# A change to a kernel

A Trainium2 kernel in raw Bass. Each change is traced through the code before it is run; then its result is given, and at the end why.

## The inputs

From the reference program:

~~~python
D_MODEL = 1024
BATCH = 1
SEQ = 512
DEPTH = 2
PLE_DIM = 256
EPS = 1e-6
BLOCK = 128
SB_HEADS = 8
SB_DIM = 64
SB_WIDTH = SB_HEADS * SB_DIM
HG_HEADS = 4
HG_DK = 128
HG_DV = 128
HG_QK = HG_HEADS * HG_DK
HG_V = HG_HEADS * HG_DV
HG_CHUNK = 64
AB_SPLITS = [SB_WIDTH] * 3 + [HG_QK] * 2 + [HG_V] * 2
AB_IN = sum(AB_SPLITS)
AB_OUT = SB_WIDTH + HG_V
SW_HEADS = 16
SW_KV_HEADS = 4
SW_DIM = 64
SW_GROUP = SW_HEADS // SW_KV_HEADS
WINDOW = 128
C_IN = (SW_HEADS + 2 * SW_KV_HEADS) * SW_DIM
C_OUT = SW_HEADS * SW_DIM
N_BUCKETS = 32
MAX_DISTANCE = 128
D_FF = 2816
CONV_W = 3
N_EVEN = (DEPTH + 1) // 2
N_ODD = DEPTH // 2
DEPTH_2 = 1
CHUNK = 64
Q_BLOCK = 128
DIFF_HEADS = 8
DIFF_DH = 64
DIFF_W = DIFF_HEADS * 2 * DIFF_DH
CH_HEADS = 8
CH_DH = 64
CH_W = CH_HEADS * CH_DH
CH_LEFT = 8
REL_CLIP = 128
PEER_HEADS = 8
PEER_NKEYS = 128
PEER_NEXP = PEER_NKEYS * PEER_NKEYS
PEER_DKEY = 128
PEER_TOPK = 16
PEER_BLOCK = 128
IN_COLS = sum(IN_SIZES)
_drawn_inputs = setup_inputs
def setup_inputs(seed=0):
    out = dict(first_inputs(seed))
    for name, value in second_inputs(seed + 1).items():
        if name != "x":
            out[name + "_2"] = value
    return out
def setup_inputs(seed=0):
    import zlib
    import numpy as np
    out = dict(_drawn_inputs(seed))
    spreads = {}
    factors = {'mix_norm': 3.307,
     'hg_out_norm': 5.742,
     'q_norm': 8.0,
     'k_norm': 8.0,
     'sinks': 8.0,
     'ffn_norm': 3.113,
     'ffn_conv_b': 3.078,
     'ple_norm': 8.0,
     'norm1_w_2': 6.333,
     'b_gate_2': 8.0,
     'diff_lq1_2': 8.0,
     'diff_lk1_2': 5.402,
     'diff_lq2_2': 4.599,
     'diff_lk2_2': 3.41,
     'diff_subln_w_2': 8.0,
     'chunk_rel_bias_2': 8.0,
     'norm2_w_2': 8.0,
     'peer_wq_2': 6.434,
     'peer_keys_2': 6.447,
     'peer_u_2': 7.09,
     'peer_v_2': 6.433,
     'final_norm_w_2': 2.782}
    for name, (base, spread) in spreads.items():
        noise = np.random.default_rng([zlib.crc32(name.encode()), seed]).standard_normal(out[name].shape)
        drawn = base * np.exp(spread * noise) if base else spread * noise
        out[name] = __import__('jax').numpy.asarray(drawn.astype(out[name].dtype))
    for name, factor in factors.items():
        out[name] = (out[name] * factor).astype(out[name].dtype)
    return out
~~~

## The kernel

This version passes the check below. Parts that the changes do not touch are left out, as marked.

~~~python
import math
from contextlib import ExitStack, contextmanager
import numpy as np
import concourse.bass as bass
import concourse.mybir as mybir
F32 = mybir.dt.float32
F32R = mybir.dt.float32r
U32 = mybir.dt.uint32
I32 = mybir.dt.int32
ACT = mybir.ActivationFunctionType
ALU = mybir.AluOpType
AX = mybir.AxisListType
P = 128
TOKENS = 512
BLOCKS = TOKENS // P
DENSE_BLOCKS = BLOCKS - 1
DENSE = DENSE_BLOCKS * P
D_MODEL = 1024
D_TILES = D_MODEL // P
# ... lines 20 to 36 left out
PEER_HEADS, PEER_KEYS, TOPK = 8, 128, 16
# ... lines 38 to 47 left out
    at, out = 0, {}
    for name, width in widths.items():
# ... lines 50 to 60 left out
    row, col = np.arange(P)[:, None], np.arange(P)[None, :]
# ... lines 62 to 89 left out
    def __init__(self, memory, tiles, low=None):
        self.memory, self.tiles = memory, tiles
# ... lines 92 to 102 left out
def cut(ap, start, size):
    return ap[:, bass.ds(start, size)]
# ... lines 105 to 119 left out
def split_product(k, out, left, right, start, stop):
    for n, (a, b) in enumerate(((0, 0), (1, 0), (0, 1))):
        last = k.nc.tensor.matmul(out, left[a], right[b], start=start and n == 0, stop=stop and n == 2,
                                  skip_group_check=True)
        if n == 0:
            begun = last
    return begun, last
class Core:
# ... lines 128 to 148 left out
        self.x_high, self.x_low, self.squared, self.summed, self.inverted = (
            self.sem(s) for s in ("operand_high", "operand_low", "squared", "squares_summed", "norm_inverted"))
# ... lines 151 to 157 left out
    def scope(self, at=None):
        before = self.pointer
        if at is not None:
            self.pointer = at
        yield
        self.pointer = before
    def take(self, columns, dtype=F32):
        self.named += 1
        at = self.arena + self.pointer
        self.pointer += (4 * columns + 31) // 32 * 32
        return self.nc.alloc_sbuf_tensor_at(f"memory_{self.named}", [P, columns], dtype, offset=at)[:, :]
# ... lines 169 to 171 left out
        before = self.counts.get(name, 0)
        self.counts[name] = before + count
        return before
    def sem(self, name):
        if self.period is None:
            return self.ctx.enter_context(self.nc.semaphore(name))
        self.period_sems.append(self.period.enter_context(self.nc.semaphore(name)))
        return self.period_sems[-1]
    def lasting(self, name):
        if name not in self.kept:
            self.kept[name] = self.ctx.enter_context(self.nc.semaphore(name))
        return self.kept[name]
# ... lines 184 to 187 left out
        stages, before = [], []
# ... lines 189 to 196 left out
        for period, _ in before:
# ... lines 198 to 208 left out
    def const(self, name):
        at, width = CONST_AT[name]
        return self.consts[:, at:at + width]
    def column(self, name, index=None):
        at, width = COLUMN_AT[name]
# ... lines 214 to 217 left out
        at = place * 2 * SLOT + n * P
# ... lines 219 to 242 left out
        self.memory = k.banks[:, index, :]
        self.before = k.users.get(index)
# ... lines 245 to 259 left out
        self.memory, self.before, self.free = k.banks[:, index, :], k.users.get(index), free
# ... lines 261 to 265 left out
    def __init__(self, k, memory, tiles, low=None):
        super().__init__(memory, tiles, low)
        self.k = k
        self.made_before = k.reserve("operand", tiles)
# ... lines 270 to 277 left out
    for kk in range(ktiles):
        if awaited:
            operand.await_tile(pe, kk)
        begun, last = split_product(k, bank.memory, weight(k, pe, first + kk), operand(kk), kk == 0, kk == ktiles - 1)
# ... lines 282 to 286 left out
    for n, kk in tiles:
        at = first + n * D_TILES + kk
# ... lines 289 to 292 left out
        begun, last = split_product(k, banks[n].memory, weight(k, pe, at), operand(kk), kk == 0, kk == D_TILES - 1)
# ... lines 294 to 298 left out
    def __init__(self, k, gain, memory, common, by_token=False):
        self.k, self.gain, self.memory, self.by_token = k, gain, memory, by_token
# ... lines 301 to 314 left out
        k.nc.scalar.activation(self.out.high(n), h, ACT.Copy, scale=k.column(self.gain, n)).then_inc(k.x_high, 1)
# ... lines 316 to 334 left out
        k.nc.tensor.matmul(self.sum_bank.memory, k.const("ones"), self.total, start=True,
                           stop=True).then_inc(k.filled, 1)
# ... lines 337 to 345 left out
        k.nc.scalar.activation(self.deviation, self.sum_bank.memory, ACT.Sqrt, bias=k.const("eps"),
                               scale=1.0 / D_MODEL).then_inc(k.freed["scalar"], 1)
# ... lines 348 to 361 left out
        self.work = [k.take(512) for _ in range(4)]
        self.rstd = k.take(512)
        self.embedding = k.take(PLE_TILES * 512)
        with k.scope(at=SMALL_AT):
# ... lines 366 to 374 left out
    with k.scope(at=B_AT):
# ... lines 376 to 405 left out
def normed_heads(k, normed, tiles, evacuate, parts, width, value_of, meet=False):
# ... lines 407 to 565 left out
    before = layer * D_TILES
# ... lines 567 to 630 left out
        with k.scope(at=X_AT + 16 * KB):
# ... lines 632 to 635 left out
        self.bank = Bank(self.k, "vector")
# ... lines 637 to 677 left out
    GROUPS = ((0, 512), (512, 512), (1024, 256))
# ... lines 679 to 682 left out
    def units(count, dtype=F32):
        return [k.take(512, dtype) for _ in range(count)]
    with k.scope(at=X_AT):
        values_b, values_a = units(BLOCKS), units(BLOCKS)
        part, softplus, behind_0, behind_1, odd_queries = (k.take(n) for n in (1280, 1280, 256, 128, 512))
    with k.scope(at=B_AT):
        queries_a, keys_a, queries_b, keep, decay, forget = (units(4) for _ in range(6))
        k_turned, to_end, from_start, states = units(4)
    gathered, gated, squares, silu_gate = k_turned, to_end, from_start, decay
    difference, scores = forget[0:2], forget[2:4]
    q_part, k_part = common.work[0:2], common.work[2:4]
    with k.scope(at=B_AT):
        stick_high, head_low, head_high, stick_low = (units(4, F32R) for _ in range(4))
    masks, weights = common.embedding, part
    with k.scope(at=SMALL_AT + 64):
# ... lines 698 to 711 left out
    (scored, absolute, exp_neg, log1p, summed, exponents, weighted, applied, half_high, half_low) = (
        k.sem("stick_" + s) for s in ("scored", "absolute", "exp_neg", "log1p", "softplus", "exponents", "weights",
                                      "applied", "half_high", "half_low"))
# ... lines 715 to 731 left out
    for t, count in enumerate(counts):
# ... lines 733 to 754 left out
        for kind, i, level in cross_uses(t):
# ... lines 756 to 769 left out
        at = BAND_AT[j]
# ... lines 771 to 781 left out
        mm = k.nc.tensor.matmul
# ... lines 783 to 847 left out
                    last = k.nc.tensor.transpose(bank[:, t], to_end[:, t], k.const("ident"))
# ... lines 849 to 877 left out
                last = k.nc.tensor.transpose(out_bank.memory[:, t], gathered[:, t], k.const("ident"))
# ... lines 879 to 938 left out
        for kk in range(D_TILES):
# ... lines 940 to 956 left out
        work = products()
# ... lines 958 to 980 left out
        for _ in work:
# ... lines 982 to 1009 left out
                v_.tensor_tensor_scan(decay[n][:, t], k.const("ones"), forget[n][:, t], 0.0, ALU.mult,
                                      ALU.add).then_inc(scanned, 1)
# ... lines 1012 to 1122 left out
        for n, buffer in enumerate(q_part + k_part):
# ... lines 1124 to 1139 left out
        for buffer in scores:
# ... lines 1141 to 1302 left out
        self.memory, self.at = k.take(count), 0
# ... lines 1304 to 1306 left out
def window_layer(k, common, normed, after_norm):
    STEPS, LAST, PAIRS, BAND = 32, 35, SW_HEADS // 2, 2 * P + 1
    with k.scope(at=X_AT):
# ... lines 1310 to 1312 left out
        turned = [k.take(512) for _ in range(3)]
    with k.scope(at=0):
        probs = [k.take(2 * BAND) for _ in range(3)]
    with k.scope(at=B_AT):
# ... lines 1317 to 1319 left out
    with k.scope(at=B_AT):
# ... lines 1321 to 1323 left out
    with k.scope(at=SMALL_AT + 64):
# ... lines 1325 to 1327 left out
     turned_up, copied, attended, squared, rooted, inverted) = (
# ... lines 1329 to 1353 left out
    score_banks = [Held(k, 2 + f, (biased, 2 * STEPS - 1 + f)) for f in range(2)]
# ... lines 1355 to 1373 left out
        mm = k.nc.tensor.matmul
# ... lines 1375 to 1425 left out
                    last = k.nc.tensor.transpose(cut(bank, f * 256 + at, P), cut(buffer(t, f), at, P), k.const("ident"))
# ... lines 1427 to 1484 left out
        work = products()
# ... lines 1486 to 1500 left out
        for _ in work:
# ... lines 1502 to 1680 left out
def branches(k, common, normed, after_norm):
    DIFF_STEPS, STEPS, LAST = 32, 48, 53
    with k.scope(at=X_AT):
# ... lines 1684 to 1689 left out
        gathered = [k.take(512) for _ in range(2)]
        third_turned = k.take(512)
    with k.scope(at=X_AT):
# ... lines 1693 to 1697 left out
    with k.scope(at=gate_at):
        merged_high = k.take(8 * 512, F32R)
    with k.scope(at=low_at):
        merged = Operand(k, merged_high, 8, k.take(8 * 512, F32R))
    with k.scope(at=SMALL_AT + 64):
        columns = Columns(k, 67)
    even, odd = common.work[0:3], [common.work[3], odd_buffer]
    turned = [cut(common.embedding, n * 512, 512) for n in range(2)] + [third_turned]
    bias = [cut(table, 1024 + n * 512, 512) for n in range(2)]
    shift, total, inverse, ratio, squares_sum, spread, factor, minus = (
        columns(n) for n in (4, 16, 8, 2, 8, 8, 8, 5))
# ... lines 1709 to 1746 left out
    score_banks = [Held(k, 2 + f, (biased, 2 * STEPS - 1 + f)) for f in range(2)]
# ... lines 1748 to 1751 left out
    last = [(Bank(k, "vector"), Bank(k, None, (gated_c, n + 1)), Bank(k, None, (k.x_low, merged.made_before + n + 1)))
            for n in range(D_TILES)]
# ... lines 1754 to 1880 left out
    def vector(dve):
# ... lines 1882 to 1905 left out
        def biased_scores(t, f):
# ... lines 1907 to 1911 left out
            v.tensor_tensor_reduce(out=buffer(t, f), in0=score_banks[f].memory[:, 0:(t % 4 + 1) * P], in1=bias_of(t, f),
                                   scale=1.0, scalar=3e38, op0=ALU.add, op1=ALU.min,
                                   accum_out=shift_of(t, f)).then_inc(biased, 1)
# ... lines 1915 to 1924 left out
        def evacuate_dense(n):
            out, scale = dense_place(n)
# ... lines 1927 to 1929 left out
        def size(group):
# ... lines 1931 to 2012 left out
    def scalar(act):
        a = k.nc.scalar
        def make_bias(head):
            if head >= 2:
                act.wait_ge(biased, 8 * (head - 1))
            a.activation(bias[head % 2], k.const("distance"), ACT.Copy,
                         scale=cut(k.const("slopes"), head, 1)).then_inc(bias_made, 1)
# ... lines 2020 to 2027 left out
        def exponent(t, f):
            act.wait_ge(biased, 2 * t + f + 1)
            a.activation(buffer(t, f), buffer(t, f), ACT.Exp, bias=shift_of(t, f), scale=-1.0,
                         accum_out=total_of(t, f)).then_inc(exped, 1)
# ... lines 2032 to 2045 left out
        def high(group):
            operand, n = (out_d, group) if group < 8 else (out_c, group - 8)
            act.wait_ge(turned_up, turn_uses[group] + 1)
            a.activation(operand.high(n), turn_banks[turn_uses[group] % 2].memory, ACT.Copy,
                         scale=k.column("subln", 0) if group < 8 else 1.0).then_inc(k.x_high, 1)
# ... lines 2051 to 2095 left out
def expert_layer(k, common, normed):
    SLOTS, UNITS = PEER_KEYS // 2, 2 * PEER_KEYS
# ... lines 2098 to 2119 stand in the diff
        hn = Operand(k, k.take(2 * D_TILES * TOKENS, F32R), D_TILES)
    key_table = common.embedding
    with k.scope(at=X_AT):
        scores = [k.take(lists * P), k.take(lists * P)]
        sums = [k.take(PEER_HEADS * TOPK * TOPK) for _ in range(2)]
# ... lines 2125 to 2131 stand in the diff
        row_col, row_col_f, chosen = k.take(2 * P), k.take(2 * P), k.take(3 * P)
        match = k.take(PEER_HEADS * TOPK * TOPK)
# ... lines 2134 to 2136 left out
    with k.scope(at=scratch_at):
        hots = [k.take(2 * BATCH * P) for _ in range(DEPTH)]
        expert_f, expert, share_of, hid, applied = (k.take(P) for _ in range(5))
        result_sums, deviation, rstd, spare = k.take(2 * BLOCKS), k.take(2 * BLOCKS), k.take(BLOCKS), k.take(8)
        gathered = [k.take(D_MODEL) for _ in range(2)]
# ... lines 2142 to 2151 left out
    with k.scope(at=B_AT):
        of_block = [k.take(D_MODEL) for _ in range(BLOCKS)]
    with k.scope(at=HN_AT):
        parts = [k.take(D_MODEL) for _ in range(2 * BLOCKS)]
    with k.scope(at=HN_AT):
        gain_row, results, last_result = k.take(D_MODEL), [k.take(D_MODEL) for _ in range(2)], k.take(D_MODEL)
    with k.scope(at=HN_AT + 16 * KB):
# ... lines 2159 to 2181 stand in the diff
        return cut(operand, n * DENSE, DENSE)
# ... lines 2183 to 2191 stand in the diff
            homes.append(LATE[(i - TAIL_FREE) % len(LATE)])
    uses, before = [], []
    for i, home in enumerate(homes):
        uses.append(homes[:i + 1].count(home))
        before.append(max([j for j in range(i) if homes[j] == home], default=None))
    (keys_in, normalised, scored, copied, order, exp_in, exp_out, chosen_ready, turned_up, emptied, activated, hot,
     weighted, made, matrix_copied, iota_placed, multiplied, high_made, ready, used, out_filled, gain_in, result_summed,
     result_sized, result_rooted, result_inverted, result_made, unit_begun, unit_high, residual_turned, residual_kept,
     tokens_turned, indexed, eaten, weighed, applied_made, scaled) = (k.lasting("experts_" + s) for s in (
         "keys_in", "normalised", "scored", "scores_copied", "order", "to_exp", "exped", "chosen", "turned", "emptied",
         "activated", "hot", "weighted", "made", "matrix_copied", "iota_placed", "multiplied", "high_made", "ready",
         "used", "out_filled", "gain_in", "result_summed", "result_sized", "result_rooted", "result_inverted",
         "result_made", "unit_begun", "unit_high", "residual_turned", "residual_kept", "tokens_turned", "indexed",
# ... lines 2205 to 2210 stand in the diff
    results_out = [k.lasting(f"experts_results_out_{n}") for n in range(2)]
    row_in = [k.lasting(f"experts_row_in_{n}") for n in range(len(gathered))]
# ... lines 2213 to 2219 left out
    score_banks = [Held(k, n, (matrix_copied, batches - 1 + n)) for n in range(2)]
# ... lines 2221 to 2227 left out
    tokens = k.banks[:, 6:8, :].rearrange("p b n -> p (b n)")
# ... lines 2229 to 2299 left out
    def tensor(pe):
        mm = k.nc.tensor.matmul
        def score(r, s):
# ... lines 2303 to 2317 left out
            last.then_inc(scored, 1)
        def turn_residual():
            for bank in token_banks:
                bank.await_free(pe)
            for n in range(D_TILES):
                last = mm(tokens[:, n * P:(n + 1) * P], cut(k.h, n * TOKENS + DENSE, P), k.const("ident"), start=True,
                          stop=True, skip_group_check=True)
            last.then_inc(residual_turned, 1)
        def turn_tokens():
# ... lines 2327 to 2333 stand in the diff
            bank = hidden_banks[n]
            bank.await_free(pe)
            unit_begins(pe, n)
# ... lines 2337 to 2353 stand in the diff
            last.then_inc(turned_up, 1)
        def matrix(g):
# ... lines 2356 to 2359 left out
            if g >= 2:
# ... lines 2361 to 2366 stand in the diff
                          start=True, stop=True, skip_group_check=True)
# ... lines 2368 to 2376 left out
        for n in range(PEER_KEYS):
            if n == 2:
                turn_tokens()
            for r in range(1, BLOCKS):
                if n in (SCORE_AT[r], SCORE_AT[r] + 1):
# ... lines 2382 to 2387 stand in the diff
        for b in range(DENSE_BLOCKS):
            for half in range(2):
                bank = out_banks[2 * b + half]
                bank.await_free(pe)
                for n in range(4):
                    mm(bank.memory[:, n * P:(n + 1) * P],
                       cut(k.h, (4 * half + n) * TOKENS + b * P, P), k.const("ident"), start=n == 0, stop=False,
                       skip_group_check=True)
# ... lines 2396 to 2402 left out
        for e in range(PEER_KEYS - 2):
            unit_begins(pe, PEER_KEYS + e)
            pe.wait_ge(ready, e + 1)
            for b in range(DENSE_BLOCKS):
                for half in range(2):
                    begun, last = apply(e, b, half)
# ... lines 2409 to 2414 left out
        for b in range(DENSE_BLOCKS):
            for half in range(2):
                begun, _ = apply(PEER_KEYS - 2, b, half)
                if b == 0 and half == 0:
                    release_unit(begun, UNITS - 2)
                _, last = apply(PEER_KEYS - 1, b, half)
# ... lines 2421 to 2434 stand in the diff
                v.tensor_tensor(applied, applied, share_of, ALU.mult).then_inc(applied_made, 1)
                dve.wait_ge(applied_made, 1)
            dve.wait_ge(eaten, i)
            v.scalar_tensor_tensor(out=tokens, in0=row, scalar=cut(applied, j, 1), in1=tokens if j else residual,
                                   op0=ALU.mult, op1=ALU.add).then_inc(eaten, 1)
    def vector(dve):
        v = k.nc.vector
# ... lines 2442 to 2449 stand in the diff
                dve.wait_ge(k.x_low, hn.made_before + n - 1)
            v.scalar_tensor_tensor(out=y, in0=cut(k.h, n * 512, 512), scalar=k.column(normed.gain, n), in1=common.rstd,
# ... lines 2452 to 2468 stand in the diff
                def of(memory, n, size):
                    return memory[:, n * size:(n + 1) * size]
                for n in range(count):
# ... lines 2472 to 2504 left out
            for s in range(2):
# ... lines 2506 to 2510 left out
                then(v.tensor_reduce(chosen[:, s * P:(s + 1) * P], match.rearrange("p (n c) -> p n c", c=TOPK), AX.X,
                                     ALU.add))
            if sparse_block:
# ... lines 2514 to 2523 stand in the diff
            v.tensor_tensor(share.rearrange("p (h r) -> p h r", h=PEER_HEADS), exps,
                            inverse.unsqueeze(2).broadcast_to(by_head), ALU.mult).then_inc(chosen_ready, 1)
# ... lines 2526 to 2556 left out
        def gated_low(e):
            dve.wait_ge(high_made, e + 1)
            v.tensor_tensor(operand_low(e % 4), gated[e % 2], operand_high(e % 4).bitcast(F32),
                            ALU.subtract).then_inc(ready, 1)
        def value_low(unit):
# ... lines 2562 to 2564 left out
            dve.wait_ge(unit_high, unit + 1)
            v.tensor_tensor(low, raw, high.bitcast(F32), ALU.subtract).then_inc(k.weights_ready[place], PIECES // 2)
        normed.vector_invert(dve)
        for n in range(D_TILES):
            query_banks[n].await_filled(dve)
            v.tensor_tensor(queries.rearrange("p (b h t) -> p h b t", b=BLOCKS, h=PEER_HEADS)[:, n],
                            by_block(query_banks[n].memory), by_block(common.rstd), ALU.mult).then_inc(k.freed["vector"], 1)
            normalise(n)
            if n:
# ... lines 2574 to 2581 stand in the diff
            one_hot(g)
            consume(len(share(IN_MATRIX, g, batches)))
# ... lines 2584 to 2586 left out
        for e in range(PEER_KEYS):
            gate(e)
            if e:
                gated_low(e - 1)
                if by_vector(PEER_KEYS + e - 1):
                    value_low(PEER_KEYS + e - 1)
            consume(max(0, planned(PEER_KEYS + e + 1) - sparse_done[0]))
# ... lines 2594 to 2604 stand in the diff
            dve.wait_ge(result_summed, 2 * n + 2)
            v.tensor_tensor(deviation[:, n:n + 1], result_sums[:, 2 * n:2 * n + 1], result_sums[:, 2 * n + 1:2 * n + 2],
                            ALU.add).then_inc(result_sized, 1)
# ... lines 2608 to 2622 left out
    def scalar(act):
# ... lines 2624 to 2633 left out
        def copy_scores(r, s):
            act.wait_ge(scored, 2 * r + s + 1)
            if r and s == 0:
                act.wait_ge(order, first_steps[r - 1] + 2)
            for n in range(2):
                a.activation(scores[0][:, (2 * s + n) * 512:(2 * s + n + 1) * 512], score_banks[n].memory,
                             ACT.Copy).then_inc(copied, 1)
        def keep_residual():
            act.wait_ge(residual_turned, 1)
            act.wait_ge(k.x_low, hn.made_before + D_TILES)
            for n in range(2):
                a.activation(residual[:, n * 512:(n + 1) * 512], token_banks[n].memory, ACT.Copy).then_inc(residual_kept, 1)
        def activate(n):
            bank, buffer = hidden_banks[n], buffers[n // 2 % 2]
# ... lines 2648 to 2661 stand in the diff
        def copy_matrix(g):
            portion = g // per_portion
# ... lines 2664 to 2668 left out
            a.activation(by_key[:, :, at:at + BATCH],
                         score_banks[g % 2].memory.rearrange("p (n t) -> p n t", t=BATCH),
                         ACT.Copy).then_inc(matrix_copied, 1)
# ... lines 2672 to 2675 left out
        def scale_rows(g):
            act.wait_ge(hot, g + 1)
            for t in range(BATCH):
                row = cut(hots[g % DEPTH], t * P, P)
                a.activation(row, row, ACT.Copy, scale=cut(turned, 2 * DENSE + g * BATCH + t, 1)).then_inc(scaled, 1)
        act.dma_start(key_table, k.dram["peer_keys"]).then_inc(keys_in, 16)
# ... lines 2682 to 2688 stand in the diff
        copy_scores(0, 0)
        copy_scores(0, 1)
# ... lines 2691 to 2693 left out
        for n in range(PEER_KEYS):
            for r in range(1, BLOCKS):
                if n in (SCORE_AT[r], SCORE_AT[r] + 1):
                    copy_scores(r, n - SCORE_AT[r])
                if n == TURN_AT[r]:
                    empty_choices(r)
# ... lines 2700 to 2706 stand in the diff
                    a.activation(exped_s, shifted, ACT.Exp).then_inc(exp_out, 1)
            activate(n)
# ... lines 2709 to 2715 left out
        for p in range(2):
            act.wait_ge(hidden_written[p], 16 * ((PEER_KEYS - GROUP) // 4))
        for e in range(PEER_KEYS):
            if e == 0:
                act.wait_ge(eaten, max(i for i in range(DOTS) if homes[i] in ASKED[len(ALWAYS):]) + 1)
            if e == 2:
# ... lines 2722 to 2728 stand in the diff
                act.wait_ge(used, e - 3)
            a.activation(operand_high(e % 4), gated[e % 2], ACT.Copy).then_inc(high_made, 1)
            if e == 1:
                unit_split(PEER_KEYS + 2)
            if e >= 3:
                unit_split(PEER_KEYS + e)
        a.activation(spare[:, 0:1], k.const("eps"), ACT.Sqrt)
# ... lines 2736 to 2742 stand in the diff
                             accum_out=result_sums[:, 2 * n + half:2 * n + half + 1]).then_inc(result_summed, 1)
            act.wait_ge(result_sized, n + 1)
            a.activation(deviation[:, BLOCKS + n:BLOCKS + n + 1], deviation[:, n:n + 1], ACT.Sqrt, bias=k.const("eps"),
                         scale=1.0 / D_MODEL).then_inc(result_rooted, 1)
# ... lines 2747 to 2752 left out
        a.activation(half, half, ACT.Copy, scale=rstd[:, n:n + 1]).then_inc(last_scaled, 1)
# ... lines 2754 to 2769 left out
    def pool_part(pool):
        issued = [0]
        def fetch(i):
            home = homes[i]
            if i == 0:
                pool.wait_ge(indexed, 1)
            if uses[i] == 1:
                if home == 2 or home in ASKED[len(ALWAYS):]:
                    pool.wait_ge(scored, 2 if home == 2 else 2 * (home - len(ALWAYS)) + 4)
                if home in (3, 4):
                    pool.wait_ge(tokens_turned, 1)
                if home >= AFTER_HIDDEN:
# ... lines 2782 to 2792 stand in the diff
                                      cut(high, n * PIECE, PIECE).bitcast(F32),
                                      ALU.subtract).then_inc(k.weights_ready[unit_place(unit)[0]], 1)
        for unit in range(UNITS):
            if not by_vector(unit):
                pool.wait_ge(unit_high, unit + 1)
                k.hold(pool)
# ... lines 2799 to 2814 stand in the diff
    first_steps = [0]
    for r in range(BLOCKS):
        first_steps.append(first_steps[-1] + (21 if ORDER[r] == DENSE_BLOCKS else 20))
    return [Stage(tensor, vector, scalar)]
def load_inputs(k):
    PARTS = [(0, 1), (1, 1), (2, 2), (4, 2), (6, 2)]
# ... lines 2821 to 2824 left out
    def load_part(eng, n):
        at, count = PARTS[n]
        eng.dma_start(cut(k.h, at * 512, count * 512), cut(k.dram["x"], at * 512, count * 512)).then_inc(x_in[n], 16)
# ... lines 2828 to 2844 left out
def program(nc, dram):
    ctx = ExitStack()
    with ctx:
# ... lines 2848 to 2852 left out
        with k.scope(at=HN_AT):
            hn = k.take(2 * D_TILES * TOKENS, F32R)
# ... lines 2855 to 2908 left out
        def _(pool):
            def split(place, turn, by_piece=False):
# ... lines 2911 to 2925 left out
                ahead = 0
                if by_piece:
# ... lines 2928 to 2932 left out
                    ahead = 2
# ... lines 2934 to 3034 left out
def build(nc, shapes):
    dram = {n: nc.dram_tensor(f"in_{n}", s, F32, kind="ExternalInput").ap() for n, s in shapes.items()}
    dram["out"] = nc.dram_tensor("out_0", (TOKENS, D_MODEL), F32, kind="ExternalOutput").ap()
    dram["window_rows"] = nc.dram_tensor("window_rows", (SW_HEADS, P, BUCKET_ROWS), F32).ap()
    dram["chunk_rows"] = nc.dram_tensor("chunk_rows", (CH_HEADS, P, TOKENS + P - 1), F32).ap()
    dram["hidden"] = nc.dram_tensor("hidden", (PEER_KEYS // 2, P, 2 * DENSE), F32).ap()
    dram["routing"] = nc.dram_tensor("routing", (DENSE // 32, P, PEER_KEYS, 32), F32).ap()
# ... lines 3042 to 3051 left out
~~~

## The check

Each version is built for the chip and then run in the instruction-level simulator with its race detector on. The run must end, and the outputs must be finite and agree with the reference within bounds. A version can fail by a data race, a semaphore race, a deadlock, NaN or inf, wrong values, a read of memory that it has not written, or a refusal by the build. The simulator fills memory that was never written with NaN and refuses most reads of bytes that still belong to an earlier tile. The race detector takes semaphore waits and drains, with what follows from them, as order. Queue order serves between TensorE's matmuls and transposes, except in the row-tile case below; on another engine it does not order a compute instruction's write after an earlier compute instruction's read, whatever the distance. It also counts as data races, when nothing orders them, two engines on one PSUM bank and 32-partition quadrant, reads included; two matmuls from different row tiles of one tiling mode into one bank and quadrant; and two Pool instructions in which different Q7 cores both read or both write the same 16 partitions, the cores being counted from each operand's start partition. A wait on an engine's compute instruction covers its earlier compute instructions. Most reads of SBUF or PSUM bytes last written under another tensor's name are refused, padding included.

## Change 1, to the kernel above

~~~diff
--- before.py
+++ after.py
@@ -2098,22 +2098,33 @@
     BATCH, DEPTH, PORTION, GROUP, GROUPS_KEPT = 4, 4, 32, 4, 3
     batches, per_portion, portions = DENSE // BATCH, PORTION // BATCH, DENSE // PORTION
     lists = 2 * PEER_HEADS
-    ORDER = [DENSE_BLOCKS] + list(range(DENSE_BLOCKS))
+    ORDER = [DENSE_BLOCKS, DENSE_BLOCKS - 1] + list(range(DENSE_BLOCKS - 1))
     RESULT_ORDER = [DENSE_BLOCKS] + list(range(DENSE_BLOCKS))
-    DOTS = P
-    SCORE_AT, EXP_AT, TURN_AT = [0, 8, 27, 50], [15, 38, 60, 82], [None, 45, 67, 84]
-    MATRIX_FIRST, MATRIX_COUNT = 85, 34
-    IN_ROUTE, IN_MATRIX, BEFORE_GATES = [0, 22, 22, 22], 50, 12
+    PICKED, GROUPS = 16, P // 16
+    WIDE, FIRST_PICKED = DENSE - PICKED, P - PICKED
+    DOTS = P + PICKED
+    ROWS = DOTS + P
+    SCORE_AT, EXP_AT, TURN_AT = [0, 8, 20, 46], [10, 32, 54, 77], [None, 40, 63, 83]
+    MATRIX_FIRST, MATRIX_COUNT = 84, 34
+    IN_ROUTE, IN_MATRIX, BEFORE_GATES = [0, 26, 27, 27], 52, 12
+    PICKED_AT, NUMBERS_AT, SUMS_AT, TOKENS_AT, FACTORS_AT = 50, 42, 45, 52, 73
+    STEP_TIMES = [32, 116, 148, 193, 201, 224, 252, 315, 343, 375, 378, 382, 405, 428, 451, 474, 497, 520]
     SPARSE_END = 123
     def planned(unit):
-        marks = [(19, 0), (42, 22), (64, 44), (84, 66), (118, 116), (125, DOTS), (PEER_KEYS + 3, DOTS),
-                 (PEER_KEYS + SPARSE_END, 2 * DOTS)]
+        marks = [(10, 0), (34, 26), (57, 53), (80, 80), (117, 132), (125, DOTS), (PEER_KEYS + 3, DOTS),
+                 (PEER_KEYS + SPARSE_END, ROWS)]
         if unit <= marks[0][0]:
             return 0
         for (u0, c0), (u1, c1) in zip(marks, marks[1:]):
             if unit <= u1:
                 return c0 + (c1 - c0) * (unit - u0) // (u1 - u0)
         return marks[-1][1]
+    def job(i):
+        if i >= DOTS:
+            return "value", i - DOTS
+        if PICKED_AT <= i < PICKED_AT + PICKED:
+            return "picked", i - PICKED_AT
+        return "sparse", i if i < PICKED_AT else i - PICKED
     def share(total, n, count):
         return range(n * total // count, (n + 1) * total // count)
     with k.scope(at=HN_AT):
@@ -2125,7 +2136,9 @@
     with k.scope(at=B_AT):
         queries = k.take(D_TILES * TOKENS)
         turned = k.take(3 * DENSE)
-        buffers = [k.take(2 * DENSE) for _ in range(2)]
+        buffer_pair = k.take(4 * DENSE)
+        buffers = [cut(buffer_pair, n * 2 * DENSE, 2 * DENSE) for n in range(2)]
+        ones = buffer_pair.rearrange("p (n t) -> p n t", t=DENSE)[:, :, WIDE:DENSE]
         scratch_at = k.pointer
         best, index = (k.take(lists * TOPK) for _ in range(2))
         picked, pick, shifted, exped_s = (k.take(PEER_HEADS * TOPK) for _ in range(4))
@@ -2159,23 +2172,32 @@
         squares = [k.take(512) for _ in range(2)]
     gathered += [of_block[DENSE_BLOCKS], parts[DENSE_BLOCKS], parts[BLOCKS + DENSE_BLOCKS]]
     ALWAYS = list(range(len(gathered)))
-    gathered += of_block[0:DENSE_BLOCKS]
+    gathered += [of_block[b] for b in ORDER[1:]]
+    picked_tokens = gathered[-1]
     ASKED = ALWAYS + list(range(len(ALWAYS), len(gathered)))
     gathered += [parts[5], parts[6]]
     LATE = ALWAYS + [len(gathered) - 2, len(gathered) - 1]
     AFTER_HIDDEN = len(gathered) - 2
     gathered += [parts[0], parts[1], parts[2], parts[4]]
     APPLIED = LATE + list(range(len(gathered) - 4, len(gathered)))
-    TAIL_FREE = 2 * DOTS - 24
+    TAIL_FREE = ROWS - 24
     residual = k.nc.alloc_sbuf_tensor_at("experts_residual", [P, D_MODEL], F32, offset=k.arena)[:, :]
     gated = [cut(x, 0, DENSE) for x in common.work[2:4]]
     three, quad = [P, BATCH, P], [P, PEER_HEADS, TOPK, TOPK]
     best4 = best.rearrange("p (s h r) -> p h s r", h=PEER_HEADS, s=2)
     def by_block(x):
         return x.rearrange("p (b t) -> p b t", t=P)
-    def hn_tile(side, n):
-        half = cut(hn.memory, side * D_TILES * TOKENS, D_TILES * TOKENS)
-        return half.rearrange("p (b k t) -> p k b t", b=BLOCKS, k=D_TILES)[:, n]
+    def hn_dense(side, n, width=DENSE, at=0):
+        return cut(hn.memory, side * D_TILES * TOKENS + n * DENSE + at, width)
+    def hn_sparse(side, n):
+        return cut(hn.memory, side * D_TILES * TOKENS + D_TILES * DENSE + n * P, P)
+    def repeated(x):
+        return x.unsqueeze(1).broadcast_to([P, GROUPS, PICKED])
+    def by_group(x):
+        return x.rearrange("p (q t) -> p q t", t=PICKED)
+    numbers, picked_hid, picked_factor, group_mask, token_mask = (
+        cut(common.work[2], at, size) for at, size in ((0, PICKED), (16, PICKED), (32, PICKED), (48, GROUPS), (64, PICKED)))
+    chooser, all_numbers, spread, placed = (cut(common.work[3], n * P, P) for n in range(4))
     def by_scalar(g):
         return g % 3 != 2
     def operand_high(n):
@@ -2183,9 +2205,10 @@
     def operand_low(n):
         return cut(operand, (4 + n) * DENSE, DENSE)
     homes = []
-    for i in range(2 * DOTS):
+    for i in range(ROWS):
         if i < DOTS:
-            homes.append(ASKED[i % (6 if i < 12 else 7 if i < 33 else 8 if i < 112 else len(ALWAYS))])
+            last_picked = PICKED_AT + PICKED
+            homes.append(ASKED[i % (6 if i < 18 else 7 if i < last_picked else 8 if i < 128 else len(ALWAYS))])
         elif i < TAIL_FREE:
             homes.append(APPLIED[(i - DOTS) % len(APPLIED)])
         else:
@@ -2205,6 +2228,10 @@
          "sparse_eaten", "weighed", "applied_made", "scaled"))
     last_weighed, last_made, last_scaled, last_half_out = (
         k.lasting("experts_last_" + s) for s in ("weighed", "made", "scaled", "half_out"))
+    (ones_placed, picked_summed, masks_made, numbered, spread_copied, numbers_made, picked_turned, picked_kept,
+     factors_made, factors_placed, factors_turned, picked_weighed) = (k.lasting("experts_" + s) for s in (
+         "ones_placed", "picked_summed", "masks_made", "numbered", "spread_copied", "numbers_made", "picked_turned",
+         "picked_kept", "factors_made", "factors_placed", "factors_turned", "picked_weighed"))
     hidden_written = [k.lasting(f"experts_hidden_written_{n}") for n in range(2)]
     stored = [k.lasting(f"experts_stored_{n}") for n in range(2)]
     group_in = [k.lasting(f"experts_group_in_{n}") for n in range(GROUPS_KEPT)]
@@ -2327,7 +2354,7 @@
             pe.wait_ge(residual_kept, 2)
             for n in range(D_TILES):
                 for side in range(2):
-                    last = mm(tokens[:, n * P:(n + 1) * P], hn_tile(side, n)[:, DENSE_BLOCKS].bitcast(F32),
+                    last = mm(tokens[:, n * P:(n + 1) * P], hn_sparse(side, n).bitcast(F32),
                               k.const("ident"), start=side == 0, stop=side == 1, skip_group_check=True)
             last.then_inc(tokens_turned, 1)
         def hidden(n):
@@ -2337,17 +2364,40 @@
             for kk in range(D_TILES):
                 if n == 0:
                     hn.await_tile(pe, kk)
-                begun, last = split_product(k, by_block(cut(bank.memory, 0, DENSE)),
+                begun, last = split_product(k, cut(bank.memory, 0, WIDE),
                                             k.tile(unit_place(n)[0], n % 2 * D_TILES + kk),
-                                            [hn_tile(side, kk)[:, 0:DENSE_BLOCKS] for side in range(2)], kk == 0, kk == D_TILES - 1)
+                                            [hn_dense(side, kk, WIDE) for side in range(2)], kk == 0, kk == D_TILES - 1)
                 if kk == 0:
                     release_unit(begun, n)
             last.then_inc(k.filled, 1)
+        def turn_picked():
+            pe.wait_ge(copied, 4 * BLOCKS)
+            pe.wait_ge(picked_summed, 1)
+            for n in range(D_TILES):
+                last = mm(score_banks[n // 4].memory[:, n % 4 * P:(n % 4 + 1) * P],
+                          cut(picked_tokens, n * P, P), k.const("ident"), start=True, stop=True,
+                          skip_group_check=True)
+            last.then_inc(picked_turned, 1)
+        def spread_numbers():
+            pe.wait_ge(masks_made, 3)
+            pe.wait_ge(numbered, 1)
+            mm(score_banks[0].memory[:, 3 * P:4 * P], chooser, all_numbers, start=True,
+               stop=True, skip_group_check=True)
+        def turn_factors():
+            pe.wait_ge(factors_placed, 1)
+            mm(score_banks[1].memory[:, 0:PICKED], placed, token_mask, start=True, stop=True,
+               skip_group_check=True).then_inc(factors_turned, 1)
         def turn_choices(r):
             pe.wait_ge(copied, 4 * min(r + 2, BLOCKS))
             pe.wait_ge(chosen_ready, r + 1)
             if r >= 2:
                 pe.wait_ge(emptied, 3 * (r - 1))
+            if r == 1:
+                spread_numbers()
+            if r == 2:
+                pe.wait_ge(picked_kept, 2)
+            if r == BLOCKS - 1:
+                turn_factors()
             for n in range(3):
                 last = k.nc.tensor.transpose(score_banks[0].memory[:, n * P:(n + 1) * P], chosen[:, n * P:(n + 1) * P],
                                              k.const("ident"))
@@ -2361,6 +2411,7 @@
                 pe.wait_ge(matrix_copied, g - 1)
             else:
                 pe.wait_ge(emptied, 3 * DENSE_BLOCKS)
+                pe.wait_ge(picked_weighed, 1)
             by_key = score_banks[g % 2].memory.rearrange("p (n t) -> p t n", t=BATCH)
             for t in range(BATCH):
                 last = mm(by_key[:, t, :], cut(hots[g % DEPTH], t * P, P), cut(hots[g % DEPTH], (BATCH + t) * P, P),
@@ -2382,6 +2433,8 @@
                     score(r, n - SCORE_AT[r])
                 if n == TURN_AT[r]:
                     turn_choices(r)
+            if n == TOKENS_AT:
+                turn_picked()
             hidden(n)
             for g in matrix_after.get(n, ()):
                 matrix(g)
@@ -2421,14 +2474,17 @@
                 last.then_inc(out_filled, 1)
     def sparse(dve, i):
         v = k.nc.vector
-        j = i % DOTS
+        kind, j = job(i)
         row = gathered[homes[i]]
         dve.wait_ge(row_in[homes[i]], 16 * uses[i])
         if i == 0:
             dve.wait_ge(tokens_turned, 1)
-        if i < DOTS:
-            v.tensor_tensor_reduce(out=row, in0=row, in1=tokens, scale=1.0, scalar=0.0, op0=ALU.mult, op1=ALU.add,
-                                   accum_out=cut(hid, j, 1)).then_inc(eaten, 1)
+        if i == PICKED_AT:
+            dve.wait_ge(picked_kept, 2)
+        if kind != "value":
+            of, to = (tokens, hid) if kind == "sparse" else (picked_tokens, picked_hid)
+            v.tensor_tensor_reduce(out=row, in0=row, in1=of, scale=1.0, scalar=0.0, op0=ALU.mult, op1=ALU.add,
+                                   accum_out=cut(to, j, 1)).then_inc(eaten, 1)
         else:
             if j == 0:
                 dve.wait_ge(weighed, 1)
@@ -2442,8 +2498,46 @@
         steps_done, sparse_done = [0], [0]
         def consume(count):
             for _ in range(count):
+                if sparse_done[0] == NUMBERS_AT:
+                    take_numbers()
+                if sparse_done[0] == SUMS_AT:
+                    sum_picked()
                 sparse(dve, sparse_done[0])
                 sparse_done[0] += 1
+        def sum_picked():
+            dve.wait_ge(k.x_low, hn.made_before + D_TILES)
+            dve.wait_ge(scored, 2 * BLOCKS)
+            v.tensor_tensor(picked_tokens.rearrange("p (n q t) -> p n q t", q=GROUPS, t=PICKED),
+                            *(cut(hn.memory, side * D_TILES * TOKENS, D_TILES * DENSE).rearrange(
+                                "p (n t) -> p n t", t=DENSE)[:, :, WIDE:DENSE].bitcast(F32).unsqueeze(2).broadcast_to(
+                                    [P, D_TILES, GROUPS, PICKED]) for side in range(2)),
+                            ALU.add).then_inc(picked_summed, 1)
+        def make_masks():
+            ident = k.const("ident")
+            v.tensor_copy(by_group(chooser), repeated(ident[:, FIRST_PICKED:P])).then_inc(masks_made, 1)
+            v.tensor_reduce(group_mask, by_group(ident), AX.X, ALU.add).then_inc(masks_made, 1)
+            v.tensor_reduce(token_mask, ident.rearrange("p (q t) -> p t q", t=PICKED), AX.X, ALU.add).then_inc(masks_made, 1)
+        def of_group(x):
+            return x.unsqueeze(2).broadcast_to([P, GROUPS, PICKED])
+        def take_numbers():
+            dve.wait_ge(spread_copied, 1)
+            dve.wait_ge(masks_made, 3)
+            v.tensor_tensor(by_group(spread), by_group(spread), of_group(group_mask), ALU.mult).then_inc(numbers_made, 1)
+            dve.wait_ge(numbers_made, 1)
+            v.tensor_reduce(picked_hid, spread.rearrange("p (q j) -> p j q", j=PICKED), AX.X, ALU.add).then_inc(numbers_made, 1)
+            dve.wait_ge(numbers_made, 2)
+            v.tensor_copy(numbers.bitcast(U32), picked_hid).then_inc(numbers_made, 1)
+            dve.wait_ge(numbers_made, 3)
+        def place_factors():
+            dve.wait_ge(factors_made, 1)
+            v.tensor_tensor(by_group(placed), picked_factor.unsqueeze(1).broadcast_to([P, GROUPS, PICKED]),
+                            of_group(group_mask), ALU.mult).then_inc(factors_placed, 1)
+        def weigh_picked():
+            dve.wait_ge(factors_turned, 1)
+            dve.wait_ge(emptied, 6)
+            shares_picked = cut(turned, 2 * DENSE + WIDE, PICKED)
+            v.tensor_tensor(shares_picked, shares_picked, score_banks[1].memory[:, 0:PICKED],
+                            ALU.mult).then_inc(picked_weighed, 1)
         def normalise(n):
             y = common.work[n % 2]
             if n >= 2:
@@ -2452,17 +2546,21 @@
                                    op0=ALU.mult, op1=ALU.mult).then_inc(normalised, 1)
         def normalised_low(n):
             dve.wait_ge(k.x_high, hn.made_before + n + 1)
-            v.tensor_tensor(hn_tile(1, n), by_block(common.work[n % 2]), hn_tile(0, n).bitcast(F32), ALU.subtract).then_inc(k.x_low, 1)
+            y = common.work[n % 2]
+            v.tensor_tensor(hn_dense(1, n), y[:, 0:DENSE], hn_dense(0, n).bitcast(F32), ALU.subtract)
+            v.tensor_tensor(hn_sparse(1, n), y[:, DENSE:TOKENS], hn_sparse(0, n).bitcast(F32), ALU.subtract).then_inc(k.x_low, 1)
         def route(r):
-            step, left = [0], [IN_ROUTE[r]]
+            step, left, counting = [0], [IN_ROUTE[r]], [IN_ROUTE[r] > 0]
             sparse_block = ORDER[r] == DENSE_BLOCKS
             def then(instruction):
                 steps_done[0] += 1
                 step[0] += 1
                 instruction.then_inc(order, 1)
-                if left[0] > 2 and (r > 1 or step[0] > 1):
-                    consume(1)
-                    left[0] -= 1
+                if counting[0] and step[0] <= len(STEP_TIMES):
+                    goal = IN_ROUTE[r] * STEP_TIMES[step[0] - 1] // STEP_TIMES[-1]
+                    count = max(0, goal - (IN_ROUTE[r] - left[0])) if r > 1 or step[0] > 1 else 0
+                    consume(count)
+                    left[0] -= count
                 dve.wait_ge(order, steps_done[0])
                 k.hold(dve)
             def ranked(count, width, values, spare, top, where):
@@ -2514,10 +2612,13 @@
                 then(v.scalar_tensor_tensor(out=expert_f, in0=chosen[:, 0:P], scalar=float(PEER_KEYS),
                                             in1=chosen[:, P:2 * P], op0=ALU.mult, op1=ALU.add))
                 v.tensor_copy(expert.bitcast(U32), expert_f).then_inc(indexed, 1)
+            if r == 1:
+                v.scalar_tensor_tensor(out=all_numbers, in0=chosen[:, 0:P], scalar=float(PEER_KEYS), in1=chosen[:, P:2 * P],
+                                       op0=ALU.mult, op1=ALU.add).then_inc(numbered, 1)
             consume(left[0])
             dve.wait_ge(exp_out, r + 1)
             exps = exped_s.rearrange("p (h r) -> p h r", h=PEER_HEADS)
-            left[0] = 0
+            left[0], counting[0] = 0, False
             then(v.tensor_reduce(total, exps, AX.X, ALU.add))
             then(v.reciprocal(inverse, total))
             share = share_of if sparse_block else chosen[:, 2 * P:3 * P]
@@ -2574,8 +2675,13 @@
                 normalised_low(n - 1)
         normalised_low(D_TILES - 1)
         scratch_bank.await_free(dve)
+        v.memset(ones, 1.0).then_inc(ones_placed, 1)
         for r in range(BLOCKS):
             route(r)
+            if r == 0:
+                make_masks()
+        place_factors()
+        weigh_picked()
         dve.wait_ge(emptied, 3 * DENSE_BLOCKS)
         dve.wait_ge(iota_placed, 2)
         for g in range(batches):
@@ -2594,11 +2700,11 @@
         gated_low(PEER_KEYS - 1)
         if by_vector(UNITS - 1):
             value_low(UNITS - 1)
-        consume(2 * DOTS - sparse_done[0])
+        consume(ROWS - sparse_done[0])
         dve.wait_ge(gain_in, 16)
         for n, b in enumerate(RESULT_ORDER):
             if n == BLOCKS - 1:
-                dve.wait_ge(eaten, 2 * DOTS)
+                dve.wait_ge(eaten, ROWS)
                 dve.wait_ge(result_summed, 2 * n + 1)
                 v.tensor_tensor(last_result[:, 0:512], k.banks[:, 2 * b, :], gain_row[:, 0:512],
                                 ALU.mult).then_inc(last_weighed, 1)
@@ -2648,14 +2754,16 @@
             if n % 2 == 0 and n >= 4:
                 act.wait_ge(hidden_written[n // 2 % 2], 16 * (n // 4))
             bank.await_filled(act)
-            a.activation(buffer[:, n % 2 * DENSE:(n % 2 + 1) * DENSE], cut(bank.memory, 0, DENSE),
-                         ACT.Gelu).then_inc(activated, 1)
+            a.activation(cut(buffer, n % 2 * DENSE, WIDE), cut(bank.memory, 0, WIDE), ACT.Gelu).then_inc(activated, 1)
             if n % 2 and n < PEER_KEYS - GROUP:
                 act.wait_ge(activated, n + 1)
+                act.wait_ge(ones_placed, 1)
                 act.dma_start(k.dram["hidden"][n // 2], buffer).then_inc(hidden_written[n // 2 % 2], 16)
         def empty_choices(r):
             b = ORDER[r]
             act.wait_ge(turned_up, r)
+            if r == 1:
+                a.activation(spread, score_banks[0].memory[:, 3 * P:4 * P], ACT.Copy).then_inc(spread_copied, 1)
             for n in range(3):
                 a.activation(cut(turned, n * DENSE + b * P, P), score_banks[0].memory[:, n * P:(n + 1) * P],
                              ACT.Copy).then_inc(emptied, 1)
@@ -2682,7 +2790,9 @@
         normed.scalar_root(act)
         for n in range(D_TILES):
             act.wait_ge(normalised, n + 1)
-            a.activation(hn_tile(0, n), by_block(common.work[n % 2]), ACT.Copy).then_inc(k.x_high, 1)
+            y = common.work[n % 2]
+            a.activation(hn_dense(0, n), y[:, 0:DENSE], ACT.Copy)
+            a.activation(hn_sparse(0, n), y[:, DENSE:TOKENS], ACT.Copy).then_inc(k.x_high, 1)
             if n == 5:
                 unit_split(0)
                 unit_split(1)
@@ -2700,7 +2810,16 @@
                     if r == BLOCKS - 1:
                         a.activation(iota, k.const("iota"), ACT.Copy).then_inc(iota_placed, 1)
                         act.wait_ge(emptied, 3 * DENSE_BLOCKS)
+                        act.wait_ge(picked_weighed, 1)
                         a.activation(shares, cut(turned, 2 * DENSE, DENSE), ACT.Copy).then_inc(iota_placed, 1)
+            if n == TOKENS_AT:
+                act.wait_ge(picked_turned, 1)
+                for half in range(2):
+                    a.activation(picked_tokens[:, half * 512:(half + 1) * 512], score_banks[half].memory,
+                                 ACT.Copy).then_inc(picked_kept, 1)
+            if n == FACTORS_AT:
+                act.wait_ge(eaten, PICKED_AT + PICKED)
+                a.activation(picked_factor, picked_hid, ACT.Gelu).then_inc(factors_made, 1)
             for r in range(BLOCKS):
                 if n == EXP_AT[r]:
                     act.wait_ge(exp_in, r + 1)
@@ -2722,7 +2841,7 @@
                 act.wait_ge(eaten, DOTS)
                 a.activation(applied, hid, ACT.Gelu).then_inc(weighed, 1)
             if e == SPARSE_END:
-                act.wait_ge(eaten, max(i for i in range(2 * DOTS) if homes[i] > LATE[-1]) + 1)
+                act.wait_ge(eaten, max(i for i in range(ROWS) if homes[i] > LATE[-1]) + 1)
                 act.dma_start(gain_row, k.dram["final_row"]).then_inc(gain_in, 16)
             act.wait_ge(multiplied, e + 1)
             if e >= 4:
@@ -2736,7 +2855,7 @@
         for n, b in enumerate(RESULT_ORDER):
             for half in range(2):
                 if n == 0:
-                    act.wait_ge(eaten, 2 * DOTS)
+                    act.wait_ge(eaten, ROWS)
                 else:
                     act.wait_ge(out_filled, 2 * b + half + 1)
                 a.activation(squares[half], k.banks[:, 2 * b + half, :], ACT.Square,
@@ -2782,11 +2901,14 @@
                     hidden_banks[-1].await_filled(pool)
             if before[i] is not None:
                 pool.wait_ge(eaten, before[i] + 1)
+            kind, j = job(i)
+            if i == PICKED_AT:
+                pool.wait_ge(numbers_made, 3)
             table = k.dram["peer_u"] if i < DOTS else k.dram["peer_v"]
-            j = i % DOTS
+            of = numbers if kind == "picked" else expert
             k.nc.gpsimd.indirect_dma_start(
                 gathered[home], None, table,
-                bass.IndirectOffsetOnAxis(ap=expert[:, j:j + 1].bitcast(U32), axis=0)).then_inc(row_in[home], 16)
+                bass.IndirectOffsetOnAxis(ap=of[:, j:j + 1].bitcast(U32), axis=0)).then_inc(row_in[home], 16)
         def make_low(unit, n):
             raw, high, low = halves(unit)
             k.nc.gpsimd.tensor_tensor(cut(low, n * PIECE, PIECE), cut(raw, n * PIECE, PIECE),
@@ -2799,16 +2921,16 @@
                 for n in range(PIECES // 2):
                     make_low(unit, n)
             if unit < PEER_KEYS:
-                ahead = 4 if unit < 32 else 5 if unit < 54 else 6
-                goal = planned(unit - 3) + ahead if unit > 20 else 0
+                ahead = 4 if unit < 34 else 5 if unit < 70 else 6
+                goal = planned(unit - 3) + ahead if unit > 13 else 0
             else:
-                goal = min(2 * DOTS, planned(unit) + 8)
+                goal = min(ROWS, planned(unit) + 8)
             if unit < PEER_KEYS + 3:
                 goal = min(goal, DOTS + len(ALWAYS))
             while issued[0] < goal:
                 fetch(issued[0])
                 issued[0] += 1
-        while issued[0] < 2 * DOTS:
+        while issued[0] < ROWS:
             fetch(issued[0])
             issued[0] += 1
     k.expert_pool = pool_part
~~~

### Trace

1. Hunks in order.
   - Constants: ORDER becomes [3,2,0,1]; PICKED=16, WIDE=368, DOTS=144, ROWS=272; new schedules, `planned` and `job`.
   - `buffer_pair` replaces two buffers, with `ones` as columns 368:384 of its four units.
   - `gathered` homes 5,6,7 become of_block[2],[0],[1]; `picked_tokens` is home 7.
   - hn layout becomes `hn_dense`/`hn_sparse`; small tiles go into common.work[2] and [3].
   - Homes are renumbered and twelve lasting semaphores added.
   - PE: `hidden` narrows to 368; `turn_picked`, `spread_numbers` and `turn_factors` write score banks 0 and 1.
   - DVE: picked dots, masks, numbers, sums, factors, the ones memset and a time-based `consume`.
   - ACT: narrower Gelu, spread copy, picked copy, factor Gelu and extra waits.
   - Pool: `numbers` indexes the picked fetches; goals change.

2. Does the hn layout match its readers? Side 0 dense spans columns 0..3071 and sparse 3072..4095, which is parts[3]. Side 1 sparse is 7168..8191, parts[7]. Those are homes 3 and 4, still gated by `tokens_turned`. The unincremented dense instruction on ACT and on DVE is followed by an incremented sparse one, and a wait covers earlier instructions.

3. Is the picked arithmetic right? `chooser[p,q*16+t]` is 1 for p=112+t, so `chooser.T @ all_numbers` puts token 112+t's 128 numbers on partition q*16+t. The group mask keeps segment q, and the reduction over q leaves number q*16+j in column j. These integers stay below 16384. ORDER[1]=2, and dense tokens 368..383 are tokens 112..127 of block 2, matching WIDE. In return, `placed.T @ token_mask` gives, for choice q*16+j and token t, the factor from partition q*16+t column j. That is the layout of `turned`. Hidden value 1 then passes the weighted share through. Values agree.

4. Are `picked_tokens` features ordered? The sum stores tile n at n*128+q*16+t, the matmul with identity turns each 128 columns, and bank n//4 gets features n*128+p. This is the same order as `tokens`.

5. Can fetch 71, the first use of home 7 with `before` None, overwrite `picked_tokens` during the picked dots 50..65? Its own wait is only `scored` 8. The pool issues in order, however, and fetch 66 has home 66%8=2, whose previous use is 65 (65%7=2). So it waits `eaten` ≥ 66, and all picked reads have finished. The number 66 closes it.

6. Query bytes: `sum_picked` writes of_block[1] after `scored` 8, when ORDER[3]=1 has been scored. Homes 5 and 6 wait for 4 and 6, the scores of blocks 2 and 0. These agree with the new order.

7. Bank 0 at n=52: can `turn_picked` meet ACT's reads of turn 1? It waits `copied` 16. ACT's copies at n=46,47 come after the spread copy and three emptied copies at n=40, so the wait covers them. Turn 2 waits `picked_kept` 2 before rewriting bank 0. `turn_factors` writes bank 1 after that. `weigh_picked` reads bank 1 while PE and ACT use bank 0. Matrices 0 and 1 wait `picked_weighed`.

8. score(3) at n=46 follows turn 1 at n=40; its own waits are left out. The spread copy precedes the emptied copies on ACT, so any wait on those covers it.

9. Small tiles in work[2] and work[3]. `make_masks` is awaited by `masks_made` 3. In `take_numbers` every dependent step has a wait, and the last wait also precedes the first accumulator write into `picked_hid`. ACT reads `picked_hid` after `eaten` 66. `place_factors` waits `factors_made`. Before gates overwrite work[2], DVE has waited `factors_turned`, which covers PE reads of `placed` and `token_mask` and DVE's own earlier reads. The pool's index reads are finished because their rows were awaited by `row_in`. Other users of these buffers in left-out lines cannot be checked.

10. `turned` is rewritten in place for 16 columns: DVE waits `emptied` 6 (3 suffices for block 2). ACT copies `shares` after `picked_weighed`. DVE's one-hot work waits `iota_placed` 2, which follows that ACT wait, so DVE's own write is ordered too.

11. `ones`: memset fills columns 368:384, Gelu writes 0:368, and the DMA waits `ones_placed`. The last group, not stored, is also whole, since the four units were all filled. The matrix gate therefore never reads unwritten bytes there.

12. Could the new waits cycle? Counts: routes take 26+27+27=80, matrices 52, gates 12, total 144=DOTS.
   - n=32, `exp_in` 2: the small steps at 375..382 look like the shift, before six equal steps of 23. Items used by then: 26*382//520=19. With units split through 33, the pool has planned(30)+4=21+4=25.
   - n=40: route 1 needs 26; planned(38)+5=30+5=35.
   - n=52: item 45 is needed at step 10; planned(50)+5=44+5=49, and `scored` 8 was given at n=47.
   - n=54: items to index 45 are wanted, planned(52)+5=52. The fetch at 50 waits `numbers_made` 3, made before item 42 from ACT's n=40 copy.
   - n=73: item 65; planned(71)+6=69+6=75.
   - n=77: index 71 or so; planned(75)+6=80.
   - n=83: `turn_factors` needs `factors_placed`, issued after route 3, whose last item 79 is within planned(81)+6.
   The place of `exp_in` is not printed; step times suggest it. Even at step 17, route 2 needs items through 50, and 52 are issued.

13. Order near the end of the matrices: item 131 at g=95, n about 117; unit 118 gives planned(115)+6=129+6=135. Value rows use i-144 and the 149 cap gives homes 0..4. `APPLIED` still has 11 homes, and gain_row waits for the last item in `range(ROWS)` whose home is past `LATE[-1]`. Nothing is stranded.

14. Operand legality: `sum_picked` has three free dimensions, the same depth as `quad`. `weigh_picked` has one PSUM input. The matmuls of `turn_picked`, `spread_numbers` and `turn_factors` are fp32 with at most 128 columns, and the memset is on SBUF. `buffer_pair` takes 6144 bytes as before. `all_numbers` reads `chosen`; PE's turn 1 waits `numbered`, so whatever waits for turned choices covers that read.

15. `ones` is written after `scratch_bank.await_free`, and ACT at n=1 waits for it. What frees the scratch bank is left out, but this same gate preceded routing already.

16. No printed line fails. The riskiest new access is the fetch into home 7 over `picked_tokens`, closed by fetch 66's `eaten` ≥ 66. The residue is the unseen tenancy of common.work and the tight pacing between pool and ACT. The forecast is a pass.

Verdict before the run: it passes the check (chance of passing: 81 in 100).

### Result

The version passed the check. It also gave the right result on a Trainium2 chip.

## Why change 1 passed

A near version read memory that it had not written, or went out of bounds:

~~~text
RuntimeError: Attempt to read data for sbuf tensor experts_residual_252 (id: 212) accessed memory that's potentially conflicting with
  - memory_204_253 (line 168, 
~~~

From that version to this one:

~~~diff
--- before.py
+++ after.py
@@ -2108,5 +2108,5 @@
     MATRIX_FIRST, MATRIX_COUNT = 84, 34
     IN_ROUTE, IN_MATRIX, BEFORE_GATES = [0, 26, 27, 27], 52, 12
-    PICKED_AT, NUMBERS_AT, TOKENS_AT, FACTORS_AT = 50, 42, 50, 73
+    PICKED_AT, NUMBERS_AT, SUMS_AT, TOKENS_AT, FACTORS_AT = 50, 42, 45, 52, 73
     STEP_TIMES = [32, 116, 148, 193, 201, 224, 252, 315, 343, 375, 378, 382, 405, 428, 451, 474, 497, 520]
     SPARSE_END = 123
@@ -2199,6 +2199,4 @@
         cut(common.work[2], at, size) for at, size in ((0, PICKED), (16, PICKED), (32, PICKED), (48, GROUPS), (64, PICKED)))
     chooser, all_numbers, spread, placed = (cut(common.work[3], n * P, P) for n in range(4))
-    with k.scope(at=0):
-        picked_sum = k.take(D_MODEL)
     def by_scalar(g):
         return g % 3 != 2
@@ -2378,5 +2376,5 @@
             for n in range(D_TILES):
                 last = mm(score_banks[n // 4].memory[:, n % 4 * P:(n % 4 + 1) * P],
-                          cut(picked_sum, n * P, P), k.const("ident"), start=True, stop=True,
+                          cut(picked_tokens, n * P, P), k.const("ident"), start=True, stop=True,
                           skip_group_check=True)
             last.then_inc(picked_turned, 1)
@@ -2503,13 +2501,17 @@
                 if sparse_done[0] == NUMBERS_AT:
                     take_numbers()
+                if sparse_done[0] == SUMS_AT:
+                    sum_picked()
                 sparse(dve, sparse_done[0])
                 sparse_done[0] += 1
-        def prepare_picked():
+        def sum_picked():
             dve.wait_ge(k.x_low, hn.made_before + D_TILES)
-            v.tensor_tensor(picked_sum.rearrange("p (n q t) -> p n q t", q=GROUPS, t=PICKED),
+            dve.wait_ge(scored, 2 * BLOCKS)
+            v.tensor_tensor(picked_tokens.rearrange("p (n q t) -> p n q t", q=GROUPS, t=PICKED),
                             *(cut(hn.memory, side * D_TILES * TOKENS, D_TILES * DENSE).rearrange(
                                 "p (n t) -> p n t", t=DENSE)[:, :, WIDE:DENSE].bitcast(F32).unsqueeze(2).broadcast_to(
                                     [P, D_TILES, GROUPS, PICKED]) for side in range(2)),
                             ALU.add).then_inc(picked_summed, 1)
+        def make_masks():
             ident = k.const("ident")
             v.tensor_copy(by_group(chooser), repeated(ident[:, FIRST_PICKED:P])).then_inc(masks_made, 1)
@@ -2678,5 +2680,5 @@
             route(r)
             if r == 0:
-                prepare_picked()
+                make_masks()
         place_factors()
         weigh_picked()
~~~

The most fragile place is the home of the spread-out activations that `turn_picked` reads. The near version took `picked_sum` with `k.scope(at=0)`, so it began at `k.arena`. `residual` also begins there: `offset=k.arena`, `[P, D_MODEL]`. ACT fills `residual` before `turn_tokens`. After `route(0)`, `prepare_picked` wrote `picked_sum` over it. The first value row then read `residual` through `in1=tokens if j else residual`. The message names `experts_residual_252` as the tensor read. `memory_204_253` is `picked_sum`: line 168 is the allocation in `take`, the suffix 253 follows 252, and no allocation stands between `residual` and `picked_sum` in the near version. The rule that bytes last written under another name are refused comes from the check's text and the message.

This version writes the sum into `picked_tokens`, which is `of_block[1]`. Its query bytes are dead only once block 1, `ORDER[3]`, is scored, and `dve.wait_ge(scored, 2 * BLOCKS)` waits for that. The sum therefore moves to `SUMS_AT` 45 and `TOKENS_AT` to 52. ACT overwrites the bytes with the turned tokens only after `picked_turned`. The first row fetched into that home is 71, queued behind fetch 66, which waits `eaten` ≥ 66. `residual` keeps its bytes.

The trace in hindsight. The forecast was right. Step 6 decided it, with step 5: the sum goes into query bytes already scored, and no row lands there before the picked dots end. The trace never checked that `residual` stays untouched, which is what the near version broke.

Step 12 is false in "item 45 is needed at step 10": 27*375//520 is 19, so 26+19 items end at index 44. Item 45 comes at step 13, where 27*405//520 is 21, and `sum_picked`, which `turn_picked` waits for, is issued just before it, so it needs only items to index 44. "Items to index 45" at n=54 is likewise 44 if `exp_in` lies at steps 10 to 12. The fetched counts still cover both.

Steps 8, 9, 12 and 15 rested partly on left-out lines or a guess; the pass settles those doubts for this version.

To carry over. When a change adds a staging buffer at a fixed offset, list every tensor placed on those bytes, and check that for each value they then hold, its last read comes before the new write. If a dying buffer is reused instead, find the wait that covers its last reader.
